# A change to a kernel

A Trainium2 kernel in Tile. Each change is traced through the code before it is run; then its result is given, and at the end why.

## The inputs

From the reference program:

~~~python
D_MODEL = 1024
BATCH = 1
SEQ = 1024
DEPTH = 2
N_MIXERS = 2
N_A_LAYERS = (DEPTH + 1) // 2
N_B_LAYERS = DEPTH // 2
HGRN_EXPAND = 128
HGRN_HEADS = D_MODEL // HGRN_EXPAND
HGRN_HEAD_K = HGRN_EXPAND
HGRN_HEAD_V = D_MODEL // HGRN_HEADS
HGRN_CHUNK = 32
CONV_WIDTH = 31
D_FF = 4 * D_MODEL
DEEPNORM_ALPHA = (2.0 * DEPTH) ** 0.25
DEEPNORM_BETA = (8.0 * DEPTH) ** -0.25
LN_EPS = 1e-5
RMS_EPS = 1e-6
GATE_EPS = 1e-6
kernel_name = "hgrn2_conformer_interleaved_deepnorm"
_drawn_inputs = setup_inputs
def setup_inputs(seed: int = 0) -> dict:
    key = jax.random.key(seed)
    ks = jax.random.split(key, 20)
    D, F, K = D_MODEL, D_FF, CONV_WIDTH
    beta = DEEPNORM_BETA
    def nrm(k, shape, scale):
        return jax.random.normal(k, shape, jnp.float32) * scale
    x = nrm(ks[0], (BATCH, SEQ, D), 1.0)
    ln_mix_g = 1.0 + nrm(ks[1], (DEPTH, D), 0.02)
    ln_mix_b = nrm(ks[2], (DEPTH, D), 0.02)
    ln_ffn_g = 1.0 + nrm(ks[3], (DEPTH, D), 0.02)
    ln_ffn_b = nrm(ks[4], (DEPTH, D), 0.02)
    ffn_w1 = nrm(ks[5], (DEPTH, D, F), D ** -0.5 * beta)
    ffn_w2 = nrm(ks[6], (DEPTH, F, D), F ** -0.5 * beta)
    col_scale = jnp.concatenate([jnp.ones((2 * D,), jnp.float32), jnp.full((D,), beta, jnp.float32),
                                 jnp.ones((D,), jnp.float32)])
    a_w_in = nrm(ks[7], (N_A_LAYERS, D, 4 * D), D ** -0.5) * col_scale
    a_lb_logits = nrm(ks[8], (N_A_LAYERS, D), 0.5)
    a_norm_g = 1.0 + nrm(ks[9], (N_A_LAYERS, D), 0.02)
    a_w_out = nrm(ks[10], (N_A_LAYERS, D, D), D ** -0.5 * beta)
    b_w_pw1 = nrm(ks[11], (N_B_LAYERS, D, 2 * D), D ** -0.5)
    b_b_pw1 = nrm(ks[12], (N_B_LAYERS, 2 * D), 0.02)
    b_w_dw = nrm(ks[13], (N_B_LAYERS, K, D), K ** -0.5)
    b_b_dw = nrm(ks[14], (N_B_LAYERS, D), 0.02)
    b_ln_g = 1.0 + nrm(ks[15], (N_B_LAYERS, D), 0.02)
    b_ln_b = nrm(ks[16], (N_B_LAYERS, D), 0.02)
    b_w_pw2 = nrm(ks[17], (N_B_LAYERS, D, D), D ** -0.5 * beta)
    b_b_pw2 = nrm(ks[18], (N_B_LAYERS, D), 0.02)
    return {"x": x, "ln_mix_g": ln_mix_g, "ln_mix_b": ln_mix_b, "ln_ffn_g": ln_ffn_g, "ln_ffn_b": ln_ffn_b,
            "ffn_w1": ffn_w1, "ffn_w2": ffn_w2,
            "a_w_in": a_w_in, "a_lb_logits": a_lb_logits, "a_norm_g": a_norm_g, "a_w_out": a_w_out,
            "b_w_pw1": b_w_pw1, "b_b_pw1": b_b_pw1, "b_w_dw": b_w_dw, "b_b_dw": b_b_dw,
            "b_ln_g": b_ln_g, "b_ln_b": b_ln_b, "b_w_pw2": b_w_pw2, "b_b_pw2": b_b_pw2}
def setup_inputs(seed=0):
    import zlib
    import numpy as np
    out = dict(_drawn_inputs(seed))
    spreads = {}
    factors = {'a_norm_g': 8.0,
     'b_b_pw1': 8.0,
     'b_b_dw': 7.133,
     'b_ln_g': 8.0,
     'b_ln_b': 8.0,
     'b_b_pw2': 4.16}
    for name, (base, spread) in spreads.items():
        noise = np.random.default_rng([zlib.crc32(name.encode()), seed]).standard_normal(out[name].shape)
        drawn = base * np.exp(spread * noise) if base else spread * noise
        out[name] = __import__('jax').numpy.asarray(drawn.astype(out[name].dtype))
    for name, factor in factors.items():
        out[name] = (out[name] * factor).astype(out[name].dtype)
    return out
~~~

## The kernel

This version passes the check below. Parts that the changes do not touch are left out, as marked.

~~~python
from contextlib import ExitStack
from math import prod
import concourse.bass as bass
import concourse.tile as tile
from concourse import mybir
from concourse.masks import make_identity
F32 = mybir.dt.float32
F32R = mybir.dt.float32r
I32 = mybir.dt.int32
AF = mybir.ActivationFunctionType
ALU = mybir.AluOpType
PSUM = bass.MemoryType.PSUM
P = 128
D = 1024
S = 1024
KB = D // P
H = 8
HT = 512
NTB = HT // P
TAPS = 31
PAD = TAPS - 1
NFC = 8
ALPHA = 4.0 ** 0.25
LN_EPS = 1e-5
RMS_EPS = 1e-6
GATE_EPS = 1e-6
QSCALE = 2.0**-30
NRM, LB, BPW1, BDW, CLG, CLB, TAP = 0, 8, 16, 32, 40, 48, 56
NPAR = TAP + KB * TAPS
KBYTES = 220
NPOOL = 12
SEQ = "P00 P01 P02 P03 P04 P05 P06 P07 P10 P11 P12 P13 N0 P14 F0 P15 P16 S0 P17 UA0 UA1 UA2 UA3 UA4 N1 UA5 F1 UA6 S1 UA7 UB0 UB1 UB2 UB3 UB4 UB5 UB6 UB7"
ORDER = (1, 2, 6, 5, 7, 3, 4)
class Ring:
    def __init__(self, views):
        self.views, self.at = list(views), 0
    def __call__(self):
        self.at += 1
        return self.views[(self.at - 1) % len(self.views)]
class Slots:
    def __init__(self, nc, vector, slots, raws=None, spare=None, rate=0, until=0):
        self.nc, self.vector, self.slots, self.raws = nc, vector, slots, raws
        self.queue, self.todo, self.behind = [], [], []
        self.spare, self.rate, self.until, self.made = spare, rate, until, 0
    def plan(self, aps):
        self.todo.extend(aps)
    def split(self, slot, raw, c=slice(None)):
        self.nc.scalar.copy(out=slot[:, 0, c], in_=raw[:, c])
        self.vector.tensor_tensor(out=slot[:, 1, c], in0=raw[:, c], in1=slot[:, 0, c].bitcast(F32), op=ALU.subtract)
    def load(self, pieces=1):
        src, slot = self.todo.pop(0), self.slots()
        self.queue.append(slot)
        if isinstance(src, tuple):
# ... lines 54 to 58 left out
        if self.behind:
            self.nc.gpsimd.tensor_copy(out=raw[:, :1], in_=self.behind.pop())
        step = 1024 // pieces
        for i in range(pieces):
# ... lines 63 to 70 left out
    def ahead(self, n):
        while self.todo and len(self.queue) < n:
            for _ in self.load():
                pass
    def take(self, n=1):
        self.ahead(n)
        got, self.queue = self.queue[:n], self.queue[n:]
        return got
class Clocked:
    def __init__(self, engine, clock, cost):
        self.engine, self.clock, self.cost = engine, clock, cost
    def __getattr__(self, name):
        op = getattr(self.engine, name)
        def timed(*args, **kw):
            self.clock[0] += self.cost(name, args, kw)
            return op(*args, **kw)
        return timed
WAIT = object()
class Background:
    def __init__(self):
        self.jobs, self.pooled, self.chores = [], [], []
        self.pe, self.dve, self.pool, self.margin, self.hold = [0.0], [0.0], [0.0], 0.0, False
    def pump(self):
        now = self.pe[0] - self.margin
        while True:
            busy = False
            for jobs, clock in ((self.pooled, self.pool), (self.jobs, self.dve)):
                if jobs and clock[0] < now and not (self.hold and clock is self.pool):
                    busy |= self.step(jobs)
            if not busy:
                break
        for clock in (self.pool, self.dve):
            clock[0] = max(clock[0], now)
    @staticmethod
    def step(jobs):
        at = next(jobs[0], jobs)
        if at is jobs:
            jobs.pop(0)
        return at is not WAIT
    def flush(self, job):
        for jobs in (self.pooled, self.jobs):
            while job in jobs:
                self.step(jobs)
    def chore(self):
        if self.chores:
            self.chores.pop(0)()
    def done(self):
        while self.chores:
            self.chore()
def columns(ap):
    return prod(ap.shape[1:])
def vector_cost(name, args, kw):
    return 0.13 + columns(kw["out"] if "out" in kw else args[0]) / 900 if name != "bn_stats" else 0.65
def pool_cost(name, args, kw):
    return 0.1 + columns(kw["out"] if "out" in kw else args[0]) / 410
def tensor_cost(name, args, kw):
    return 0.013 + columns(args[0]) / 2390 if name == "matmul" else 0.112
def body(ctx, tc, d, out):
    nc = tc.nc
    cst = ctx.enter_context(tc.tile_pool(name="cst", bufs=1))
    stat = ctx.enter_context(tc.tile_pool(name="stat", bufs=4))
    dram = ctx.enter_context(tc.tile_pool(name="dram", bufs=1, space=bass.MemoryType.DRAM))
    space = ctx.enter_context(tc.tile_pool(name="space", bufs=1)).ring(KBYTES * 1024)
    banks = ctx.enter_context(tc.tile_pool(name="ps", bufs=1, space=PSUM)).tile([P, 8, HT], F32, name="ps")
    edge = [0]
    def view(kb, shape, dt=F32, name="t"):
        at, top = int(kb * 1024), KBYTES * 1024
        if at < edge[0]:
            if edge[0] < top:
                space.tile([P, (top - edge[0]) // 4], F32, name="gap")
            edge[0] = 0
        if at > edge[0]:
            space.tile([P, (at - edge[0]) // 4], F32, name="gap")
        edge[0] = at + (prod(shape) + 7) // 8 * 32
        return space.tile([P, *shape], dt, name=name)
    def ring(kbs, shape, name, dt=F32):
        return Ring([view(kb, shape, dt, name) for kb in kbs])
    def run(kb, n, size):
        return [kb + i * size for i in range(n)]
    def slots(kbs, name):
        return ring(kbs, (2, 1024), name, F32R)
    def raws(kbs, name="raw"):
        return ring(kbs, (1024,), name)
    def bank(ids):
        return Ring([banks[:, i] for i in ids])
    class Room:
        def __init__(self, parts, want):
            self.rings = {}
            parts = [list(p) for p in parts]
            for name, (shape, n, *dt) in sorted(want.items(), key=lambda w: -prod(w[1][0])):
                kb, at = (prod(shape) + 7) // 8 / 32, []
                for _ in range(n):
                    part = next(p for p in parts if p[1] - p[0] >= kb)
                    at.append(part[0])
                    part[0] += kb
                self.rings[name] = ring(at, shape, name, *dt)
        def __call__(self, name):
            return self.rings[name]()
# ... lines 169 to 173 left out
    def acc():
        return rings["mm"]()
    def aux():
        return rings["aux"]().rearrange("p (a b) -> p a b", a=NTB)
    def product(ps, parts, start=True):
        n = len(parts)
        for i, ((lh, ll), (rh, rl)) in enumerate(parts):
            tensor.matmul(ps, lh, rh, start=start and i == 0, stop=False, skip_group_check=not start)
            tensor.matmul(ps, lh, rl, start=False, stop=False, skip_group_check=not start)
            tensor.matmul(ps, ll, rh, start=False, stop=i == n - 1, skip_group_check=not start)
        bg.chore()
        bg.pump()
    def products(pss, lists):
        n = len(lists[0])
        for i in range(n):
            for ps, parts in zip(pss, lists):
                (lh, ll), (rh, rl) = parts[i]
                tensor.matmul(ps, lh, rh, start=i == 0, stop=False)
                tensor.matmul(ps, lh, rl, start=False, stop=False)
                tensor.matmul(ps, ll, rh, start=False, stop=i == n - 1)
    def two(t, *rest):
        return t[(slice(None), 0) + rest], t[(slice(None), 1) + rest]
    def narrow(w, xt):
        return [(two(w, slice(k * P, (k + 1) * P)), two(xt, k)) for k in range(KB)]
    def wide(xt, t, ws):
        return [(two(xt, k, slice(t * P, (t + 1) * P)), two(ws[k // 2], slice((k % 2) * HT, (k % 2 + 1) * HT))) for k in range(KB)]
    def half_x(kb, name):
        return view(kb, (2, KB, HT), F32R, name)
    par = cst.tile([P, NPAR], F32, name="par")
    ident = cst.tile([P, P], F32, name="ident")
# ... lines 204 to 206 left out
    def load_x(h):
        xt = x0T[h]
        for k in range(0, KB, 2):
            raw = xraw().rearrange("p (a b) -> p a b", a=2)
            nc.sync.dma_start(out=raw, in_=d["xT"][h, :, k : k + 2, :])
            for i in range(2):
                nc.scalar.copy(out=xt[:, 0, k + i, :], in_=raw[:, i])
                vector.tensor_tensor(out=xt[:, 1, k + i, :], in0=raw[:, i], in1=xt[:, 0, k + i, :].bitcast(F32), op=ALU.subtract)
            yield xt
# ... lines 216 to 225 left out
    for _ in load_x(1):
# ... lines 227 to 229 left out
    p1 = Room(
        ((128, 160), (192, 200), (212, KBYTES)),
        {
            "mask": ((3, P), 1), "qn": (wide_t, 2), "kn": (wide_t, 2), "at": (rows, 2), "sq": (wide_t, 1), "q": (wide_t, 2), "k": (wide_t, 2),
            "F": (wide_t, 2), "G": (wide_t, 2), "qd": (wide_t, 2), "kd": (wide_t, 2), "dec": ((NTB,), 2), "kt": (rows, 2), "o": (rows, 1), "state": ((P,), 2),
        },
# ... lines 236 to 240 left out
    nhalf = cst.tile([P, 8], F32, name="nhalf")
    nc.gpsimd.memset(nhalf, -0.5)
    one = cst.tile([P, 1], F32, name="one")
    nc.gpsimd.memset(one, 1.0)
    def power_m_half(dst, src, n):
        nc.gpsimd.tensor_tensor(out=dst, in0=src, in1=nhalf[:, :n], op=ALU.pow)
    lg = par[:, LB : LB + H]
    sm = cst.tile([P, 4, H], F32, name="sm")
    lb, oml = cst.tile([P, H], F32, name="lb"), cst.tile([P, H], F32, name="oml")
# ... lines 250 to 256 left out
    def block_sums(name, layer, c, after):
        t = sums[name, layer, c] = dram.tile([4, P, 1024], F32, name=f"sum_{name}{layer}{c}")
        v, w = t.rearrange("a p n -> p a n"), d[name][layer, c].rearrange("a p n -> p a n")
        nc.sync.dma_start(out=t[0:4:2, 0, 0:1], in_=after)
        nc.sync.dma_start(out=v[:, 0:2], in_=w[:, 0:4:2])
        nc.sync.dma_start(out=v[:, 2:4], in_=w[:, 0:2])
        nc.gpsimd.dma_start(out=v[:, 0:2], in_=w[:, 2:4], accum_op=ALU.add)
        for i in (2, 3):
            nc.gpsimd.dma_start(out=v[:, i], in_=v[:, i - 1], accum_op=ALU.add, max_dma_last_dim=4096)
    to_sum = [(*of, c) for of in (("w1q", 0), ("w2", 0), ("w2", 1)) for c in range(NFC)]
    def form(name, layer, c, i):
        w, t = d[name][layer, c], sums[name, layer, c]
        return {1: w[0], 2: w[1], 6: t[2], 5: t[1], 7: t[0], 3: t[3], 4: w[3]}[i]
    od = [[dram.tile([P, NTB, HT], F32, name=f"od{n}{h}") for h in range(2)] for n in range(2)]
    yn = [[None, None], [None, None]]
    def heads_back(n):
        for half in range(2):
            yn[n][half] = view(64 + 16 * n + 8 * half, (NTB, HT), F32, "yn")
            nc.sync.dma_start(out=yn[n][half], in_=od[n][half])
    def gates(n, half, t, ws):
        if True:
# ... lines 278 to 285 left out
            ss = stat.tile([P, 2, 4], F32, tag="ss", name="ss")
# ... lines 287 to 295 left out
    def ps1(name):
        return banks[:, 7, :P] if name == "pst" else banks[:, rps[name]].rearrange("p (a b) -> p a b", a=NTB)
    mask = p1("mask")
    nc.sync.dma_start(out=mask, in_=d["mask"])
    qn, kn, at = ([p1(n) for _ in range(2)] for n in ("qn", "kn", "at"))
    for t in qn + kn + at:
        nc.gpsimd.memset(t, 0.0)
    count = {"nk": 0, "at": 0}
    vts, carry = {}, {}
    def lr(t, n):
        v = t.rearrange("p (b h n) -> p b h n", h=2, n=n)
        return v[:, :, 0, :], v[:, :, 1, :]
    def last(v, n):
        return v[:, :, n - 1 : n].to_broadcast([P, v.shape[1], n])
    def mul(o, a, b):
        vector.tensor_tensor(out=o, in0=a, in1=b, op=ALU.mult)
    def recurrence(h, half, zq, zf, carry):
        sq = p1("sq")
        nc.scalar.activation(sq, zq, AF.Sigmoid)
        q = p1("q")
        vector.scalar_tensor_tensor(out=q, in0=zq, scalar=QSCALE, in1=sq, op0=ALU.mult, op1=ALU.mult)
        k = p1("k")
        nc.scalar.activation(k, zf, AF.Sigmoid)
        nc.scalar.activation(k, k, AF.Identity, bias=lb[:, h : h + 1], scale=oml[:, h : h + 1])
        yield
        vt, state = vts[h // 4][0], carry[h]
        F = p1("F")
        vector.tensor_scalar(out=F, in0=k, scalar1=GATE_EPS, scalar2=None, op0=ALU.max)
        nc.scalar.activation(k, k, AF.Identity, bias=one, scale=-1.0)
        G = p1("G")
        (f_l, f_r), (g_l, g_r) = lr(F, 1), lr(G, 1)
        nc.scalar.copy(out=g_l, in_=f_r)
        nc.gpsimd.memset(g_r, 1.0)
        mul(f_r, f_r, f_l)
        def double(n):
            (f_l, f_r), (g_l, g_r) = lr(F, n), lr(G, n)
            mul(g_l, g_l, last(f_r, n))
            mul(f_r, f_r, last(f_l, n))
        double(2)
        (f_l, f_r), (g_l, g_r) = lr(F, 4), lr(G, 4)
        qd = p1("qd")
        kd = p1("kd")
        (q_l, q_r), (k_l, k_r) = lr(q, 4), lr(k, 4)
        vector.reciprocal(lr(qd, 4)[0], g_l)
        mul(lr(qd, 4)[0], q_l, lr(qd, 4)[0])
        mul(lr(qd, 4)[1], q_r, f_r)
        mul(lr(kd, 4)[0], k_l, g_l)
        vector.reciprocal(lr(kd, 4)[1], f_r)
        mul(lr(kd, 4)[1], k_r, lr(kd, 4)[1])
        A = at[count["at"] % 2]
        count["at"] += 1
        pd = ps1("pd")
        for c in range(NTB):
            tensor.matmul(pd[:, c, :], kd[:, c * P : (c + 1) * P], qd[:, c * P : (c + 1) * P], start=True, stop=True)
        def put(i, ps):
            vector.copy_predicated(A, mask[:, i : i + 1, :].to_broadcast([P, NTB, P]).bitcast(I32), ps)
        put(0, pd)
        double(4)
        pc = None
        for n in (8, 16, 32, 64):
            i = count["nk"] % 2
            count["nk"] += 1
            mul(lr(qn[i], n)[1], lr(q, n)[1], lr(F, n)[1])
            mul(lr(kn[i], n)[0], lr(k, n)[0], lr(G, n)[0])
            if n == 8:
                pe = ps1("pe")
            elif n == 16:
                pc = ps1("pc")
            for c in range(NTB):
                if n <= 16:
                    tensor.matmul(
                        (pe if n == 8 else pc)[:, c, :], kn[i][:, c * P : (c + 1) * P], qn[i][:, c * P : (c + 1) * P], start=True, stop=True
                    )
                else:
                    for s in range(0, P, 2 * n):
                        tensor.matmul(
                            pc[s : s + n, c, s + n : s + 2 * n],
                            kn[i][:, c * P + s : c * P + s + n],
                            qn[i][:, c * P + s + n : c * P + s + 2 * n],
                            start=True,
                            stop=True,
                        )
            if n == 8:
                put(1, pe)
            double(n)
        put(2, pc)
        mul(q, q, F)
        mul(k, k, G)
        dec = p1("dec")
        nc.scalar.copy(out=dec, in_=F.rearrange("p (c n) -> p c n", n=P)[:, :, P - 1])
        pk = ps1("pd")
        for c in range(NTB):
            tensor.transpose(pk[:, c, :], k[:, c * P : (c + 1) * P], ident)
        kt = p1("kt")
        nc.scalar.copy(out=kt, in_=pk)
        po = ps1("po")
        for c in range(NTB):
            vc = vt[:, half * NTB + c, (h % 4) * P : (h % 4 + 1) * P]
            if state is None:
                tensor.matmul(po[:, c, :], A[:, c, :], vc, start=True, stop=True)
            else:
                tensor.matmul(po[:, c, :], A[:, c, :], vc, start=True, stop=False)
                tensor.matmul(po[:, c, :], q[:, c * P : (c + 1) * P], state, start=False, stop=True)
            if half == 1 and c == NTB - 1:
                break
            pst = ps1("pst")
            tensor.matmul(pst, kt[:, c, :], vc, start=True, stop=True)
            new = p1("state")
            if state is None:
                vector.tensor_copy(out=new, in_=pst)
            else:
                vector.scalar_tensor_tensor(out=new, in0=state, scalar=dec[:, c : c + 1], in1=pst, op0=ALU.mult, op1=ALU.add)
            state = new
        o = p1("o")
        nc.scalar.activation(o, po, AF.Copy, scale=1.0 / QSCALE)
        nc.sync.dma_start(out=od[h // 4][half][:, :, h % 4 * P : (h % 4 + 1) * P], in_=o)
        for _ in range(2 if (2 * h + half) % 3 else 1):
            if to_sum:
                block_sums(*to_sum.pop(0), o[:2, 0, :1])
        carry[h] = state
        yield
    def values(n, tb):
        if tb == 0:
            vts[n] = vs(), wv.take(4)
        vt, ws = vts[n]
        ps = acc()
        half, t = divmod(tb, NTB)
        product(ps, wide(x0T[half], t, ws))
        nc.scalar.copy(out=vt[:, tb, :], in_=ps)
    more = iter(range(2 * NTB))
    for h in range(H):
        if h == 4:
            heads_back(0)
            wg = wv.take(4)
        wq, wf = wa.take(2)
        wa.ahead(2)
        carry[h] = None
        for half in range(2):
            zs = [acc(), acc()]
            if h == half == 0:
                products(zs, [narrow(w, x0T[half]) for w in (wq, wf)])
            else:
                for ps, w in zip(zs, (wq, wf)):
                    product(ps, narrow(w, x0T[half]))
            steps = recurrence(h, half, zs[0], zs[1], carry)
            next(steps)
            if h == 0:
                for tb in range(NTB):
                    values(0, half * NTB + tb)
                if half == 1:
                    wv.ahead(4)
            next(steps)
            for _ in range({1: 2, 2: 1, 3: 1}.get(h, 0)):
                values(1, next(more))
                if h == half + 2 == 3:
                    wv.ahead(4)
            if h >= 4:
                gates(0, *divmod(2 * (h - 4) + half, NTB), wg)
    def split(hi, lo, ps, scale=None):
        if scale is None:
            nc.scalar.copy(out=hi, in_=ps)
            vector.tensor_tensor(out=lo, in0=ps, in1=hi.bitcast(F32), op=ALU.subtract)
        else:
            nc.scalar.activation(hi, ps, AF.Copy, scale=scale)
            vector.scalar_tensor_tensor(out=lo, in0=ps, scalar=scale, in1=hi.bitcast(F32), op0=ALU.mult, op1=ALU.subtract)
    def vec(kb, name, layer):
        t = view(kb, (D,), F32, name)
        nc.sync.dma_start(out=t, in_=d[name][layer].partition_broadcast(P))
        return t
    def gain(kb, name, layer):
        return vec(kb, f"{name}_g", layer), vec(kb + 4, f"{name}_b", layer)
    def half_stats(bs, yt, j):
        vector.bn_stats(bs[:, j], yt[:, j * HT : (j + 1) * HT])
    def rstd_of(bs):
        mv = stat.tile([P, 5], F32, tag="mv", name="mv")
        vector.bn_aggr(mv[:, 0:2], bs)
        vector.tensor_scalar(out=mv[:, 2:3], in0=mv[:, 1:2], scalar1=LN_EPS, scalar2=None, op0=ALU.add)
        power_m_half(mv[:, 3:4], mv[:, 2:3], 1)
        return mv
    def moments(yt, behind=None):
        bs = stat.tile([P, 2, 6], F32, tag="bs", name="bs")
        if behind is not None:
            nc.gpsimd.tensor_copy(out=bs[:, 0, :1], in_=behind)
            nc.gpsimd.tensor_copy(out=bs[:, 1, :1], in_=behind)
        for j in range(2):
            half_stats(bs, yt, j)
        mv = rstd_of(bs)
        return mv[:, 0:1], mv[:, 3:4]
    def act_norm(yt, g, b, junk):
        m = stat.tile([P, 5], F32, tag="mv", name="mv")
        nc.scalar.activation(junk, yt, AF.Copy, accum_out=m[:, 0:1])
        vector.tensor_scalar(out=m[:, 1:2], in0=m[:, 0:1], scalar1=-1.0 / D, scalar2=None, op0=ALU.mult)
        nc.scalar.activation(junk, yt, AF.Square, bias=m[:, 1:2], accum_out=m[:, 2:3])
        vector.tensor_scalar(out=m[:, 3:4], in0=m[:, 2:3], scalar1=1.0 / D, scalar2=LN_EPS, op0=ALU.mult, op1=ALU.add)
        power_m_half(m[:, 4:5], m[:, 3:4], 1)
        vector.scalar_tensor_tensor(out=yt, in0=yt, scalar=m[:, 1:2], in1=g, op0=ALU.add, op1=ALU.mult)
        vector.scalar_tensor_tensor(out=yt, in0=yt, scalar=m[:, 4:5], in1=b, op0=ALU.mult, op1=ALU.add)
    def norm(yt, g, b, behind=None):
        mu, rs = moments(yt, behind)
        vector.scalar_tensor_tensor(out=yt, in0=yt, scalar=mu, in1=g, op0=ALU.subtract, op1=ALU.mult)
        vector.scalar_tensor_tensor(out=yt, in0=yt, scalar=rs, in1=b, op0=ALU.mult, op1=ALU.add)
    def turn(yt, xt, t, k0, nk):
        for k in range(0, nk, 4):
            pt = aux()
            for j in range(4):
                tensor.transpose(pt[:, j, :], yt[:, (k0 + k + j) * P : (k0 + k + j + 1) * P], ident)
            split(xt[:, 0, k : k + 4, t * P : (t + 1) * P], xt[:, 1, k : k + 4, t * P : (t + 1) * P], pt)
    def keep(half, t, src):
        nc.sync.dma_start(out=kept[half][t], in_=src)
    kept = [dram.tile([NTB, P, D], F32, name=f"kept{h}") for h in range(2)]
    hf = [[{i: dram.tile([P, 1024], F32, name=f"hf{l}_{c}_{i}") for i in ORDER} for c in range(NFC)] for l in range(2)]
    ha = [dram.tile([P, 2048], F32, name=f"ha{c}") for c in range(NFC)]
    ready = {}
    ahead = [("wpw1", (j, i)) for j in range(KB) for i in (1, 0)] + [("wpw2", (n, k)) for n in range(2) for k in range(4)] + [("w1", (i,)) for i in range(24)]
    def blocks(name, layer, c):
        return [d[name][layer, c, q] for q in range(4)]
    def forms_of(x, out, only=(5, 6, 7, 4)):
        t = {i: out(i) for i in only}
        if 5 in only:
            vector.tensor_tensor(out=t[5], in0=x[0][0], in1=x[0][1], op=ALU.subtract)
            vector.scalar_tensor_tensor(out=t[6], in0=t[5], scalar=-1.0, in1=x[1][1], op0=ALU.mult, op1=ALU.subtract)
        if 7 in only:
            vector.tensor_tensor(out=t[7], in0=x[1][1], in1=x[0][1], op=ALU.subtract)
        if 4 in only:
            vector.scalar_tensor_tensor(out=t[4], in0=t[6], scalar=-1.0, in1=x[1][0], op0=ALU.mult, op1=ALU.subtract)
        return t
    wb = Slots(nc, vector, slots(run(128, 4, 8), "wb"), rraw)
    p2 = Room(((212, KBYTES),), {"sg": (wide_t, 2), "sq2": (wide_t, 2)})
    rings["mm"] = bank((0, 1, 2, 5, 6, 7))
    heads_back(1)
    wb.plan([d["wout"][0, i] for i in range(4)])
    wa.plan([d["wg"][1, i] for i in range(4)] + [d["wout"][1, i] for i in range(4)])
    wa.ahead(4)
    wb.ahead(4)
    ws = wa.take(4)
    oT = x0T
    for half in range(2):
        for t in range(NTB):
            gates(1, half, t, ws)
        for h in range(H):
            pt = aux()
            for t in range(NTB):
                tensor.transpose(pt[:, t, :], yn[h // 4][half][:, t, h % 4 * P : (h % 4 + 1) * P], ident)
            split(oT[half][:, 0, h, :], oT[half][:, 1, h, :], pt.rearrange("p a b -> p (a b)"), par[:, NRM + h : NRM + h + 1])
    wa.ahead(4)
    g, b = gain(192, "ln_mix", 0)
    y = [view(160 + 16 * h, (NTB, D), F32, "y") for h in range(2)]
    for half in range(2):
        nc.sync.dma_start(out=y[half], in_=d["x"][half * HT : (half + 1) * HT].rearrange("(t p) c -> p t c", p=P))
    ws = [wb.take(4), wa.take(4)]
    ts, t4s = ring(run(200, 2, 2), wide_t, "t"), ring(run(212, 4, 2), wide_t, "t4")
    early = [Slots(nc, vector, slots((204,), "fw"), raws((0,))), Slots(nc, vector, slots((112, 120), "fw"), raws((96, 100)))]
    early.append(Slots(nc, vector, slots((144,), "fw"), raws((152,))))
    xf = {i: view(kb, (2, 4, HT), F32R, f"x1f{i}") for i, kb in ((6, 0), (5, 16), (3, 32), (1, 64), (2, 80), (7, 96), (4, 128))}
    early[0].plan(blocks("w1q", 0, 0)[:1])
    early[1].plan([blocks("w1q", 0, 0)[1], blocks("w1q", 0, 1)[0]])
    early[2].plan(blocks("w1q", 0, 1)[1:2])
    yb = [[[y[n][:, t, k * HT : (k + 1) * HT] for n in range(2)] for k in range(2)] for t in range(NTB)]
    tt = {}
    def x1_form(t, i, src=None, k=0):
        turn(tt[t][i] if src is None else src, xf[i], t, k, 4)
    def x1_block(half, t):
        norm(y[half][:, t, :], g, b)
        if half == 0:
            bg.chores += [lambda: x1_form(t, 1, y[0][:, t, :]), lambda: x1_form(t, 2, y[0][:, t, :], 4)]
            return
        tt[t] = forms_of(yb[t], lambda i: (t4s if i == 4 else ts)(), (5, 6, 4))
        keep(0, t, y[0][:, t, :])
        if t < NTB - 1:
            bg.chores += [lambda: x1_form(t, 6), lambda: x1_form(t, 5)]
    for half in range(2):
        for t in range(NTB):
            for n in range(2):
                ps = acc()
                product(ps, wide(oT[half], t, ws[n]))
                yv = y[half][:, t, n * HT : (n + 1) * HT]
                vector.scalar_tensor_tensor(out=yv, in0=yv, scalar=ALPHA, in1=ps, op0=ALU.mult, op1=ALU.add)
            if half == 1 and t == 0:
                early[0].ahead(1)
            x1_block(half, t)
    for e in early[1:]:
        e.ahead(2)
    def store(layer, c, i, q, src):
        dst = hf[layer][c][i].rearrange("p (q h n) -> p q h n", q=2, h=2)
        nc.sync.dma_start(out=dst if q is None else dst[:, q], in_=src)
    class Up:
        def __init__(self):
            self.zs, self.ws = bank((0, 1, 2, 5)), bank((6, 7))
            self.c = ring(run(56, 4, 2), wide_t, "c")
            self.hr = ring(run(168, 2, 8), (2, 2, HT), "hr")
            self.t = ring(run(184, 4, 2), (2, 256), "ht")
            self.of = {}
        def put(self, hr, m, n, t, src, scale):
            nc.scalar.activation(t, src, AF.Relu, scale=scale)
            nc.scalar.activation(hr[:, m, n], t, AF.Square)
        def settle(self, c):
            for q in range(2):
                self.first(self.of[c], q)
        def first(self, u, q):
            u["h", q] = self.hr()
            self.put(u["h", q], 0, 0, u[1, q], u[1, q], 1.0)
        def form(self, c, i, f, copies=None, late=False):
            u = self.of.setdefault(c, {})
            for q in range(2):
                parts = [(two(f, slice((q * 4 + k) * P, (q * 4 + k + 1) * P)), two(xf[i], k)) for k in range(4)]
                if i == 1:
                    u["z", q] = self.zs()
                if i in (2, 5):
                    u["w", q] = self.ws()
                ps = u["w" if i in (2, 5, 3) else "z", q]
                product(ps, parts, i in (1, 2, 5))
                if i in (1, 6, 5):
                    t = u[i, q] = (copies or self.c)()
                    nc.scalar.copy(out=t, in_=ps)
                elif i == 4:
                    self.put(u["h", q], 1, 0, self.c(), ps, -1.0)
                else:
                    t = u[{2: 1, 7: 5, 3: 6}[i], q]
                    vector.tensor_tensor(out=t, in0=t, in1=ps, op=ALU.add)
                    if i == 2:
                        if not late:
                            self.first(u, q)
                        continue
                    m, n, scale = {7: (1, 1, -1.0), 3: (0, 1, 1.0)}[i]
                    self.put(u["h", q], m, n, t, t, scale)
            if i == 4:
                for q in range(2):
                    b = [[u["h", q][:, k, :, n * 256 : (n + 1) * 256] for n in range(2)] for k in range(2)]
                    t = {i: self.t() for i in (5, 6, 7, 4)}
                    forms_of(b, lambda i: t[i])
                    for i, src in ((1, b[0][0]), (2, b[1][0]), (3, b[1][1]), *t.items()):
                        store(0, c, i, q, src)
                del self.of[c]
    def up_half(layer, c, half, w, st, xt):
        hr = st["hr"]()
        mine = hr if half == 0 else hr[:, :, 1]
        if half == 1:
            nc.sync.dma_start(out=hr[:, :, 0], in_=ha[c].rearrange("p (a n) -> p a n", n=256))
        for j in range(4):
            (w1,) = w.take(1)
            ps = acc()
            product(ps, narrow(w1, xt))
            w.ahead(3)
            r = st["r"]()
            nc.scalar.activation(r, ps, AF.Relu)
            at = slice(j % 2 * 4 + j // 2, j % 2 * 4 + j // 2 + 3, 2)
            nc.scalar.activation(mine[:, at], r.rearrange("p (a n) -> p a n", a=2), AF.Square)
        if half == 0:
            nc.sync.dma_start(out=ha[c].rearrange("p (a n) -> p a n", n=256), in_=hr)
            return
        b = [[hr[:, k * 4 + n * 2 : k * 4 + n * 2 + 2] for n in range(2)] for k in range(2)]
        t = {i: st["t"]() for i in (5, 6, 7, 4)}
        forms_of(b, lambda i: t[i])
        for i, src in ((1, b[0][0]), (2, b[1][0]), (3, b[1][1]), *t.items()):
            store(layer, c, i, None, src)
    def plan_down(layer, fw, fh):
        fw.plan([form("w2", layer, c, i) for i in ORDER for c in range(NFC)])
        fh.plan([hf[layer][c][i] for i in ORDER for c in range(NFC)])
    def down_all(y, fw, fh, after, then=None):
        z, w = [banks[:, gi] for gi in range(4)], [banks[:, 4 + gi] for gi in range(4)]
        place = {1: (0, 0, ALU.add), 2: (0, 0, ALU.add), 6: (0, 1, ALU.add), 5: (1, 1, ALU.subtract), 7: (1, 1, ALU.subtract)}
        place.update({3: (0, 1, ALU.add), 4: (1, 0, ALU.subtract)})
        def one(gi, i, f, h, start=False):
            half, tb = divmod(gi, 2)
            def tok(q):
                return slice(q * HT + half * 256 + tb * P, q * HT + half * 256 + (tb + 1) * P)
            parts = [(two(hp, tok(q)), two(fp, slice(q * HT, (q + 1) * HT))) for fp, hp in zip(f, h) for q in range(2)]
            product((w if i in (2, 5, 3) else z)[gi], parts, start)
        def into(gi, i):
            half, tb = divmod(gi, 2)
            m, n, op = place[i]
            yv = y[half][:, n * 2 + tb, m * HT : (m + 1) * HT]
            vector.tensor_tensor(out=yv, in0=yv, in1=(w if i in (2, 5, 3) else z)[gi], op=op)
        for i in ORDER:
            for c in range(NFC if i != 4 else 2):
                f, h = fw.take(), fh.take()
                fw.ahead(4)
                fh.ahead(4)
                for gi in range(4):
                    one(gi, i, f, h, c == 0 and i in (1, 2, 5))
                    if c == NFC - 1:
                        into(gi, i)
            if i == 3:
                rings["aux"] = bank((4, 5))
                rows = [lambda gi=gi: after(gi // 2, 2 + gi % 2) for gi in range(4)]
                for _ in range(2 if then else 4):
                    rows.pop(0)()
        f, h = fw.take(NFC - 2), fh.take(NFC - 2)
        for gi in range(4):
            for c in range(0, NFC - 2, 2):
                one(gi, 4, f[c : c + 2], h[c : c + 2])
            into(gi, 4)
            if gi == 0:
                rings["aux"] = bank((0, 4))
            if gi == 1 and then:
                then()
            end = after(gi // 2, gi % 2)
            if gi == 1:
                while rows:
                    rows.pop(0)()
            if end:
                end()
    hold, staged = [], []
    def spare(after):
# ... lines 700 to 702 left out
        now = stat.tile([P, 2, 4], F32, tag="ss", name="ss")[:, 0, :1]
        nc.vector.tensor_copy(out=now, in_=after)
        if staged:
            key = staged.pop()
            nc.scalar.copy(out=slot[:, 0].bitcast(F32R), in_=raw)
            vector.tensor_tensor(out=slot[:, 1].bitcast(F32R), in0=raw, in1=slot[:, 0], op=ALU.subtract)
            ready[key] = tuple(dram.tile([P, 1024], F32, name=f"ready{len(ready)}_{i}") for i in range(2))
            for i in range(2):
                nc.sync.dma_start(out=ready[key][i], in_=slot[:, i])
        if ahead:
            name, at = ahead.pop(0)
            nc.gpsimd.tensor_copy(out=raw[:, :1], in_=now)
            nc.sync.dma_start(out=raw, in_=d[name][at])
            staged.append((name, at))
    t7s = ring((48, 50), wide_t, "t7")
    fw = Slots(nc, vector, slots((144, 152, 48, 112, 120), "fw"), raws(run(192, 4, 4) + run(160, 2, 4)), spare, 5, 50)
    fw.plan([form("w1q", 0, c, i) for c in range(NFC) for i in ORDER[2 if c < 2 else 0 :]])
    up = Up()
    def x1_late(t):
        turn(y[1][:, t, :], xf[3], t, 4, 4)
        tt[t].update(forms_of(yb[t], lambda i: t7s(), (7,)))
        x1_form(t, 7)
        keep(1, t, y[1][:, t, :])
# ... lines 726 to 735 left out
    up.ws = bank((6, 7, 3, 4))
    for c in range(NFC):
        for i in ORDER[2 if c < 2 else 0 :]:
            (f,) = fw.take(1)
# ... lines 740 to 750 left out
    for half in range(2):
# ... lines 752 to 756 left out
    def to_conv(half, t):
        def normed():
            if half or t % 2:
                norm(y[half][:, t, :], g, b, x2T[0][:, 1, KB - 1, 2 * P - 1 : 2 * P].bitcast(F32) if half else None)
            else:
                act_norm(y[half][:, t, :], g, b, fw.raws())
            keep(half, t, y[half][:, t, :])
        if half == 0:
            normed()
        else:
            bg.chores.append(normed)
        bg.chores.append(lambda: turn(y[half][:, t, :], x2T[half], t, 0, KB))
    wa = Slots(nc, vector, slots([192, 200, 208, 96, 104, 176], "wa"), raws(run(20, 3, 4)))
    steps = [(w[:-1], int(w[-1])) for w in SEQ.split()]
    def plan_conv():
        for op, i in steps:
            if op in ("P0", "P1"):
                wa.plan([ready["wpw1", (i, 1)], ready["wpw1", (i, 0)]])
            elif op == "S":
                wa.plan([ready["wpw2", (n, k)] for n in range(2) for k in range(4)])
            elif op[0] == "U":
                wa.plan([ready.get(("w1", (4 * i + j,)), d["w1"][4 * i + j]) for j in range(4)])
        wa.ahead(2)
# ... lines 780 to 782 left out
    rings["mm"] = bank((1, 5, 2, 6))
    stA = {"hr": ring(run(0, 2, 8), (8, 256), "ha"), "r": ring(run(16, 2, 2), wide_t, "r")}
    big = Room(((144, 176), (216, 220)), {"u": ((PAD + HT,), 6), "r": (wide_t, 2), "cb": (wide_t, 4), "prod": (wide_t, 3), "z": (wide_t, 2), "halo": ((KB, PAD), 1)})
    cvs = bank((3, 7))
# ... lines 787 to 813 left out
    def tap(j, i):
        return par[:, TAP + j * TAPS + i : TAP + j * TAPS + i + 1]
# ... lines 816 to 822 left out
            gate[0] = None
        for k in range(TAPS - NPOOL, TAPS):
            first = k == TAPS - NPOOL
            tp = cb if first else big("prod")
            nc.scalar.activation(tp, u[:, k : k + HT], AF.Copy, scale=tap(j, k))
            if not first:
                pool.tensor_tensor(out=cb, in0=cb, in1=tp, op=ALU.add)
                yield
    def convolve(half, j, u, sums, other):
        ca = cvs()
        if gate[1]:
            nc.vector.tensor_copy(out=ca[:, :1], in_=gate[1].pop())
        nc.scalar.activation(ca, u[:, :HT], AF.Identity, bias=par[:, BDW + j : BDW + j + 1], scale=tap(j, 0))
        for i in range(1, TAPS - NPOOL):
            if i == 6:
                while late:
                    late.pop(0)()
            vector.scalar_tensor_tensor(out=ca, in0=u[:, i : i + HT], scalar=tap(j, i), in1=ca, op0=ALU.mult, op1=ALU.add)
            yield
        bg.flush(other)
        cb = sums["cb"]
        vector.tensor_tensor(out=cb, in0=ca, in1=cb, op=ALU.add)
        yield
        def back():
            pt = aux()
            for t in range(NTB):
                tensor.transpose(pt[:, t, :], cb[:, t * P : (t + 1) * P], ident)
            nc.scalar.copy(out=ct[half][:, :, j * P : (j + 1) * P], in_=pt)
            turned[0] += 1
            if j % 4 == 3:
                if j == 3:
                    cs[half] = stat.tile([P, NTB, 2, 6], F32, tag="cs", name="cs", bufs=1)
                for t in range(NTB):
                    half_stats(cs[half][:, t], ct[half][:, t, :], j // 4)
        late.append(back)
    def normalise(half):
        for job in conv[KB * half : KB * half + KB]:
            bg.flush(job)
        while late:
            late.pop(0)()
        mv = stat.tile([P, NTB, 5], F32, tag="mv4", name="mv", bufs=2)
        for t in range(NTB):
            vector.bn_aggr(mv[:, t, 0:2], cs[half][:, t])
        vector.tensor_scalar(out=mv[:, :, 2:3], in0=mv[:, :, 1:2], scalar1=LN_EPS, scalar2=None, op0=ALU.add)
        nc.gpsimd.tensor_tensor(out=mv[:, :, 3:4], in0=mv[:, :, 2:3], in1=nhalf[:, :NTB].rearrange("p (a b) -> p a b", b=1), op=ALU.pow)
        vector.scalar_tensor_tensor(out=mv[:, :, 4:5], in0=mv[:, :, 0:1], scalar=-1.0, in1=mv[:, :, 3:4], op0=ALU.mult, op1=ALU.mult)
        for n in range(2):
            for t in range(NTB):
                cv = ct[half][:, t, n * HT : (n + 1) * HT]
                if n == 0 and t % 2:
                    vector.tensor_scalar(out=cv, in0=cv, scalar1=mv[:, t, 3:4], scalar2=mv[:, t, 4:5], op0=ALU.mult, op1=ALU.add)
                else:
                    nc.scalar.activation(cv, cv, AF.Identity, bias=mv[:, t, 4:5], scale=mv[:, t, 3:4])
    def finish(half):
        st = sT[half]
        def one(j):
            pt = rings["aux"]()
            for t in range(NTB):
                tensor.transpose(pt[:, t * P : (t + 1) * P], ct[half][:, t, j * P : (j + 1) * P], ident)
            z = big("z")
            sg = big("r")
            gj, bj = par[:, CLG + j : CLG + j + 1], par[:, CLB + j : CLB + j + 1]
            nc.scalar.activation(sg, pt, AF.Sigmoid, bias=bj, scale=gj)
            nc.scalar.activation(z, pt, AF.Identity, bias=bj, scale=gj)
            vector.tensor_tensor(out=z, in0=z, in1=sg, op=ALU.mult)
            split(st[:, 0, j, :], st[:, 1, j, :], z)
            if j == KB - 1:
                for t in range(NTB):
                    nc.sync.dma_start(out=ct[half][:, t, :], in_=kept[half][t])
        bg.chores += [lambda j=j: (one(j), one(j + 1)) for j in range(0, KB, 2)]
    def second(half):
        y = ct[half]
        bp2 = vec(184, "b_pw2", 0)
        for t in range(NTB):
            vector.scalar_tensor_tensor(out=y[:, t, :], in0=y[:, t, :], scalar=ALPHA, in1=bp2, op0=ALU.mult, op1=ALU.add)
        if half == 1:
            x3T[1] = half_x(144, "xc")
        xt = x3T[half]
        g, b = gain(184, "ln_mix", 1)
        def back(t):
            turn(y[:, t, :], xt, t, 0, KB)
            nc.scalar.activation(y[:, t, :], y[:, t, :], AF.Copy, scale=ALPHA)
        for n, t in ((n, t) for n in range(2) for t in range(NTB)):
            if t == 0:
                w = wa.take(4)
                wa.ahead(2)
            ps = acc()
            product(ps, wide(sT[half], t, w))
            yv = y[:, t, n * HT : (n + 1) * HT]
            vector.tensor_tensor(out=yv, in0=yv, in1=ps, op=ALU.add)
            if n == 1:
                norm(y[:, t, :], g, b)
                bg.chores.append(lambda t=t: back(t))
    for op, i in steps:
        if op + str(i) in ("P10", "S0", "S1", "UA0", "UB0"):
            bg.done()
        bg.hold = op in ("N", "F", "S") or bg.hold and op == "P1"
        if op == "S":
            gate[:] = sT[i][:, 1, KB - 1, :1].bitcast(F32), [ct[i][:, NTB - 1, :1]] * 2
            wa.behind = [gate[0]] * (3 if i == 0 else 0)
        bg.margin = 1e3 if op == "S" else 5.0 if op in ("N", "F") else 0.0 if op != "P1" else bg.margin
        if op in ("P0", "P1"):
            pointwise(int(op[1]), i)
        elif op == "N":
            normalise(i)
        elif op == "F":
            finish(i)
        elif op == "S":
            second(i)
        elif op == "UA":
            up_half(1, i, 0, wa, stA, x3T[0])
        else:
            if i == 0:
                wa.raws = raws((184, 188))
                stB = {"hr": ring(run(0, 2, 16), (8, 2, 256), "hb"), "r": ring(run(128, 2, 2), wide_t, "r"), "t": ring(run(112, 4, 4), (2, 2, 256), "ht")}
            if i == NFC - 1:
                fw = Slots(nc, vector, slots([64, 72, 144, 152, 200, 208, 112], "dw"), raws([132, 136, 140, 104, 108, 176], "dr"))
                fh = Slots(nc, vector, slots([80, 88, 160, 168, 96, 16, 24], "dh"))
                plan_down(1, fw, fh)
                fw.ahead(2)
                fh.ahead(2)
            up_half(1, i, 1, wa, stB, x3T[1])
    y = ct
    g, b = gain(120, "ln_ffn", 1)
    junk = view(8, (1024,), F32, "junk")
    def last_norm(half, t):
        yt, r0 = y[half][:, t, :], half * HT + t * P
        if (half, t) not in ((1, 0), (1, 1)):
            act_norm(yt, g, b, junk)
            nc.sync.dma_start(out=out[r0 : r0 + P, :], in_=yt)
            return
        mu, rs = moments(yt)
        def end():
            for n in range(2):
                c = slice(n * HT, (n + 1) * HT)
                vector.scalar_tensor_tensor(out=yt[:, c], in0=yt[:, c], scalar=mu, in1=g[:, c], op0=ALU.subtract, op1=ALU.mult)
                vector.scalar_tensor_tensor(out=yt[:, c], in0=yt[:, c], scalar=rs, in1=b[:, c], op0=ALU.mult, op1=ALU.add)
                nc.sync.dma_start(out=out[r0 : r0 + P, c], in_=yt[:, c])
        return end
    down_all(y, fw, fh, last_norm)
def _layout(inputs):
    import numpy as np
    i = {k: np.asarray(v) for k, v in inputs.items()}
    c = np.ascontiguousarray
    x = i["x"][0]
    r = {"x": c(x), "xT": c(x.reshape(2, HT, KB, P).transpose(0, 3, 2, 1))}
    w = i["a_w_in"][0]
    def cols(m, n):
        return m.reshape(KB, P, n, P).transpose(2, 1, 0, 3)
    def wide(m):
        return m.reshape(4, 2, P, 2, HT).transpose(3, 0, 2, 1, 4)
    r["wqf"] = c(np.stack([cols(w[:, :D], H), cols(w[:, D : 2 * D], H)], 1)).reshape(H, 2, P, 1024)
    r["wv"] = c(wide(w[:, 2 * D : 3 * D])).reshape(2, 4, P, 1024)
    r["wg"] = c(wide(w[:, 3 * D :])).reshape(2, 4, P, 1024)
    r["wout"] = c(wide(i["a_w_out"][0])).reshape(2, 4, P, 1024)
    r["wpw2"] = c(wide(i["b_w_pw2"][0])).reshape(2, 4, P, 1024)
    p = i["b_w_pw1"][0]
    r["wpw1"] = c(np.stack([cols(p[:, :D], KB), cols(p[:, D:], KB)], 1)).reshape(KB, 2, P, 1024)
    r["w1"] = c(cols(i["ffn_w1"][1], 32)).reshape(32, P, 1024)
    w1 = i["ffn_w1"][:1].reshape(1, 2, 4, P, NFC, 2, 2, P)
    r["w1q"] = c(w1.transpose(0, 4, 6, 1, 3, 5, 2, 7)).reshape(1, NFC, 4, P, 1024)
    w2 = i["ffn_w2"].reshape(2, NFC, 2, 2, P, 2, HT)
    r["w2"] = c(w2.transpose(0, 1, 5, 3, 4, 2, 6)).reshape(2, NFC, 4, P, 1024)
    def chan(v):
        return v.reshape(-1, P).T
    r["par"] = c(
        np.concatenate(
            [chan(i[n][0]) for n in ("a_norm_g", "a_lb_logits", "b_b_pw1", "b_b_dw", "b_ln_g", "b_ln_b")]
            + [i["b_w_dw"][0].reshape(TAPS, KB, P).transpose(2, 1, 0).reshape(P, KB * TAPS)],
            1,
        )
    )
    s, t = np.arange(P)[:, None], np.arange(P)[None, :]
    m = np.zeros((P, 3, P), np.float32)
    m[:, 0] = (s // 8 == t // 8) & (s <= t)
    m[:, 1] = (s // 16 == t // 16) & (s // 8 < t // 8)
    m[:, 2] = s // 16 < t // 16
    r["mask"] = m
    for n in ("ln_mix_g", "ln_mix_b", "ln_ffn_g", "ln_ffn_b"):
        r[n] = c(i[n])
    r["b_pw2"] = c(i["b_b_pw2"])
    return r
def kernel(**inputs):
    import concourse.bacc as _bacc
    from concourse.bass_utils import run_bass_kernel_spmd as _run
    nc = _bacc.Bacc("TRN2", target_bir_lowering=False, num_devices=1, dynamic_dma_scratch_size=1024)
    arrays, aps = {}, {}
    for name, a in _layout(inputs).items():
        arrays[f"in_{name}_dram"] = a
        aps[name] = nc.dram_tensor(f"in_{name}_dram", a.shape, mybir.dt.from_np(a.dtype), kind="ExternalInput").ap()
    out = nc.dram_tensor("out_0_dram", (S, D), F32, kind="ExternalOutput").ap()
    with tile.TileContext(nc, schedule_with_timeline_sim=True) as tc, ExitStack() as ctx:
        body(ctx, tc, aps, out)
    r = _run(nc, [arrays], core_ids=[0])
    return r.results[0]["out_0_dram"].reshape(1, S, D)
~~~

## The check

Each version is built for the chip and then run in the instruction-level simulator with its race detector on. The run must end, and the outputs must be finite and agree with the reference within bounds. A version can fail by a data race, a semaphore race, a deadlock, NaN or inf, wrong values, a read of memory that it has not written, or a refusal by the build. The simulator fills memory that was never written with NaN and refuses most reads of bytes that still belong to an earlier tile. Tile gives a tile its slot at its first write; tiles of one tag take their slots in the order in which the code first writes them, while other ready work may be reordered; a deadlock over slots is found when the kernel is built. The race detector takes semaphore waits and drains, with what follows from them, as order. Queue order serves between TensorE's matmuls and transposes, except in the row-tile case below; on another engine it does not order a compute instruction's write after an earlier compute instruction's read, whatever the distance. It also counts as data races, when nothing orders them, two engines on one PSUM bank and 32-partition quadrant, reads included; two matmuls from different row tiles of one tiling mode into one bank and quadrant; and two Pool instructions in which different Q7 cores both read or both write the same 16 partitions, the cores being counted from each operand's start partition. A wait on an engine's compute instruction covers its earlier compute instructions. Most reads of SBUF or PSUM bytes last written under another tensor's name are refused, padding included.

## Change 1, to the kernel above

~~~diff
--- before.py
+++ after.py
@@ -409,9 +409,7 @@
         o = p1("o")
         nc.scalar.activation(o, po, AF.Copy, scale=1.0 / QSCALE)
         nc.sync.dma_start(out=od[h // 4][half][:, :, h % 4 * P : (h % 4 + 1) * P], in_=o)
-        for _ in range(2 if (2 * h + half) % 3 else 1):
-            if to_sum:
-                block_sums(*to_sum.pop(0), o[:2, 0, :1])
+        block_sums(*to_sum.pop(0), o[:2, 0, :1])
         carry[h] = state
         yield
     def values(n, tb):
@@ -572,6 +570,8 @@
                 vector.scalar_tensor_tensor(out=yv, in0=yv, scalar=ALPHA, in1=ps, op0=ALU.mult, op1=ALU.add)
             if half == 1 and t == 0:
                 early[0].ahead(1)
+            if t % 2:
+                block_sums(*to_sum.pop(0), y[half][:2, t, :1])
             x1_block(half, t)
     for e in early[1:]:
         e.ahead(2)
@@ -935,13 +935,15 @@
             if i == 0:
                 wa.raws = raws((184, 188))
                 stB = {"hr": ring(run(0, 2, 16), (8, 2, 256), "hb"), "r": ring(run(128, 2, 2), wide_t, "r"), "t": ring(run(112, 4, 4), (2, 2, 256), "ht")}
-            if i == NFC - 1:
+            if i == NFC - 2:
                 fw = Slots(nc, vector, slots([64, 72, 144, 152, 200, 208, 112], "dw"), raws([132, 136, 140, 104, 108, 176], "dr"))
                 fh = Slots(nc, vector, slots([80, 88, 160, 168, 96, 16, 24], "dh"))
                 plan_down(1, fw, fh)
                 fw.ahead(2)
                 fh.ahead(2)
             up_half(1, i, 1, wa, stB, x3T[1])
+            if to_sum:
+                block_sums(*to_sum.pop(0), stB["hr"].views[(stB["hr"].at - 1) % 2][:2, 0, 0, :1])
     y = ct
     g, b = gain(120, "ln_ffn", 1)
     junk = view(8, (1024,), F32, "junk")
~~~

### Trace

1. The diff, hunk by hunk.
 - Hunk 1, `recurrence`: one unguarded `block_sums(*to_sum.pop(0), o[:2, 0, :1])` replaces the loop of one or two guarded calls. It touches `to_sum`, `sums` and the DRAM tiles `sum_*`.
 - Hunk 2, output projection loop: adds `block_sums` at odd `t`, with `after = y[half][:2, t, :1]`.
 - Hunk 3a: `fw`, `fh`, `plan_down(1, ...)` and both `ahead(2)` move from `i == NFC - 1` (7) to `i == NFC - 2` (6). They touch `form("w2", 1, c, i)`, `hf[1][c][i]` and the ring views at 64 to 208 KiB.
 - Hunk 3b: a guarded `block_sums` after each UB `up_half`, reading `stB["hr"]`.

2. Counting `to_sum`. `to_sum = [(*of, c) for of in (("w1q", 0), ("w2", 0), ("w2", 1)) for c in range(NFC)]` has 24 entries. Indices 0-7 are w1q layer 0, 8-15 are w2 layer 0, and 16-23 are w2 layer 1.
 Before the change, `2 * h + half` runs 0..15. Six values (0, 3, 6, 9, 12, 15) give one pop and ten give two, so 26 attempts cover all 24 under the guard.
 After hunk 1 there are 16 calls and 16 pops, taking indices 0-15. The list never empties there, so the unguarded pop cannot raise. Eight entries remain.

3. Hunk 2 by hand. `half` 0, `t` 1 and 3 pop 16 and 17. `half` 1, `t` 1 and 3 pop 18 and 19. These are w2 layer 1, c = 0..3. Remaining: c = 4, 5, 6, 7.
 Is `y[half][:2, t, :1]` written? The `nc.sync.dma_start(out=y[half], ...)` load and the `yv` updates precede it. Its shape is [2, 1], matching `t[0:4:2, 0, 0:1]`. The in-place `norm` in `x1_block` follows as a write after a tracked DMA read, and Tile generates that wait.

4. Hunk 3b by hand. The `else` branch runs for UB0..UB7, since `SEQ` ends "UB0 ... UB7" and `steps` splits the last digit off.
 After UB0 the pop is c = 4, after UB1 c = 5, after UB2 c = 6, after UB3 c = 7. The guard skips UB4..UB7.
 Does `form` miss a key? `plan_down` at UB6 evaluates `sums["w2", 1, c]` for c = 0..7, and all eight exist since UB3. Layer 0's `fw.plan([form("w1q", 0, c, i) ...` needs indices 0-7, made in `recurrence`. Both lookups are met.
 The operand `views[(at - 1) % 2]` is the `hr` just taken by `st["hr"]()`. Element `[:2, 0, 0, :1]` lies in `hr[:, :, 0]`, written by the DMA from `ha[c]`.

5. Hunk 3a, the loads of `fh`. `fh.plan([hf[layer][c][i] for i in ORDER for c in range(NFC)])` begins with `hf[1][0][1]` and `hf[1][1][1]`. `fh.ahead(2)` loads only these, which `store` wrote in UB0 and UB1. The data is present at UB6. `fw.ahead(2)` loads `w[0]` for c = 0, 1, which are inputs.

6. Hunk 3a, the ring space. `view` takes tiles from one ring of 220 KiB. A lower address fills to the top with `gap` and wraps, and a higher one fills the distance with `gap`. A new view's bytes go to the new tile at its first write, so any old tile on those bytes must be finished with by then.
 `stB` holds `hr` at 0-16 and 16-32 KiB (8·2·256·4 = 16 KiB each), `r` at 128-132 KiB, and `t` at 112-128 KiB.
 `fh` slots are 8 KiB each: the views at 16 and 24 cover 16-32 KiB, the second `hr` view. The `fw` slot at 112 covers `t` views 0 and 1.

7. Which `hr` view does each trip take? `Ring.__call__` gives view `i % 2` at UB `i`. UB6 takes view 0 and UB7 takes view 1, at 16 KiB.
 In the passing code the views are made before UB7, which then still writes `hr` view 1 and all four `t` views. A view made before the last use of an older tile is therefore tolerated by itself. This agrees with a slot being given at the first write. The overlap of step 6 matters only for slots first written early.

8. Which slots are written early? `fw.ahead(2)` writes slots 64 and 72 with raws 132 and 136. `fh.ahead(2)` writes slots 80 and 88. Slots 16, 24 and 112 wait for `down_all`.
 Who else uses 64-96 and 132-140 KiB in UB6? `up_half` uses `wa` slots (192, 200, 208, 96, 104, 176), raws 184 and 188, `x3T[1]` at 144-176 (`half_x(144, "xc")`), and `stB`. None falls in those ranges, and UB6 and UB7 touch the same set of tiles.
 `bg.done()` at UB0 empties the chores, and UA7 precedes UB0, so `x3T[0]` has had its last read.
 The places of `ct`, `sT` and `x3T[0]`, and the body of `load`, are left out. `ct` stays live into `down_all` beside slots 64-88, so it cannot share those bytes.

9. Timing of the late sums. `block_sums` chains copies and accumulating gpsimd DMAs on one DRAM tile. The Trainium skill, "DMA: Bandwidth & Descriptors", states that an accumulating DMA needs a wait on earlier accesses of its bytes; Tile tracks these through tile `t`. The `after` read of `hr` precedes its rewrite two trips later, also tracked. No PSUM bank or engine operand changes.

10. Weighing. All 24 sums are built before their first lookup, and the early loads read written DRAM into space unused by UB6 and UB7. The riskiest new access is the early write of slots 64-88 and raws 132-136 at UB6, closed by `wa` and `stB` lying at other addresses. A remaining doubt is the ring's release order, which the printed lines do not show. The forecast is a pass.

Verdict before the run: it passes the check (chance of passing: 80 in 100).

### Result

The version passed the check.

## Why change 1 passed

A near version failed with a data race:

~~~text
RaceCondition: Single-core race (core 0)
READ(hb_12399) without proper synchronization with prior op WRITE(x0T_96) which is DVE instruction #2, but this READ is only synchronized with DVE instructions through #0. The current op is SDMA packets on HWDGE queue of SP (qSPDynamicHW) engines 0,1 (#16 on engine 0).
Prior Instruction I-103 : DVE TensorTensor wait:S[Activation_49]>=2 out=[dt.float32r@x0T_96_set+4096:[[8192, 128], [1, 512]]] in=[dt.float32@raw_74_set:[[1024, 128], [1, 512]], dt.float32@x0T_96_set:[[8192, 128], [1, 512]]] op=AluOpType.subtract  update:S[DVE_49]++1
[cut]
~~~

From that version to this one:

~~~diff
--- before.py
+++ after.py
@@ -944,5 +944,5 @@
             up_half(1, i, 1, wa, stB, x3T[1])
             if to_sum:
-                block_sums(*to_sum.pop(0), stB["hr"].views[stB["hr"].at % 2][:2, 0, 0, :1])
+                block_sums(*to_sum.pop(0), stB["hr"].views[(stB["hr"].at - 1) % 2][:2, 0, 0, :1])
     y = ct
     g, b = gain(120, "ln_ffn", 1)
~~~

`block_sums` uses `after` only to order its DMA chain. The value lands in `t[0:4:2, 0, 0:1]`, and the copies into `v[:, 0:2]` and `v[:, 2:4]` overwrite it. The new call after `up_half` holds only if `after` names a tile that already has a writer.

The rule comes from the code and the check. `Ring.__call__` increments `at` and returns `views[(at - 1) % len]`, and a tile gets its slot at its first write. The passing index `(stB["hr"].at - 1) % 2` is the view just taken, whose element `[:2, 0, 0, :1]` was filled by `dma_start(out=hr[:, :, 0], in_=ha[c]...)`.

The near version uses `at % 2`. After UB0 `at` is 1, so it reads view 1 at 16 KiB, first written in UB1. That read has no writer to wait on. The message shows an SP DMA on engines 0,1 reading `hb_12399`, early in its queue (#16), synchronized with DVE only through #0. It races I-103, likely the `subtract` in `load_x`. That write goes to `x0T_96` at +4096 elements, 16 KiB into a row of 8192, which matches view 1 if that tile starts at 0 KiB (its place is not printed).

All 24 sums (16 + 4 + 4) exist by UB3, before `plan_down` at UB6. A chip run: not run.

The trace in hindsight. Step 4 decided it: it identified `views[(at - 1) % 2]` as the `hr` just taken and named the DMA from `ha[c]` as its writer. Step 10 ranked the early slot writes as riskiest, while the near version's fault lay in this index.

Step 8 is false in "UB6 and UB7 touch the same set of tiles": UB6 takes `hr` view 0 and UB7 takes view 1, as step 7 itself states. Neither view lies in 64-96 or 132-140 KiB, so the conclusion stands. Step 1 is false in "the ring views at 64 to 208 KiB": `fh` also has slots at 16 and 24 KiB, as step 6 states, and no conclusion rests on that range.

Steps 5 and 8 rested on left-out lines (`load`, the place of `ct`), and step 7 on an inference about the ring. The pass settles step 10's doubt about release order, for the simulator only.

To carry over. When a change reads a ring view by hand-computed index to order later work, run the counter for the first trip and confirm the index names the view just written. A view with no writer yet gives the read nothing to wait on.
